# A change to a kernel

A Trainium2 kernel in raw Bass. Each change is traced through the code before it is run; then its result is given, and at the end why.

## The inputs

From the reference program:

~~~python
D_MODEL = 1024
BATCH = 1
SEQ = 512
DEPTH = 1
D_MIX = D_MODEL
ATTN_QK_DIM = 32
ATTN_V_DIM = 2 * ATTN_QK_DIM
N_ATTN_HEADS = (D_MIX // 2) // ATTN_V_DIM
W_ATTN_QK = N_ATTN_HEADS * 2 * ATTN_QK_DIM
W_ATTN = N_ATTN_HEADS * ATTN_V_DIM
ROT_DIM = ATTN_QK_DIM // 4
ROPE_THETA = 500000.0
Q_BLOCK = 128
POS_OFFSET_MAX = 1024
S5_GROUP_CH = 16
S5_STATE = 64
W_S5 = D_MIX - W_ATTN
S5_GROUPS = W_S5 // S5_GROUP_CH
S5_MIN_STEP = 1e-3
S5_MAX_STEP = 1e-1
D_IN_PROJ = 2 * W_ATTN_QK + W_ATTN + W_S5
N_EXPERTS = 32
TOP_K = 4
D_FF = D_MODEL
SWIGLU_ALPHA = 1.702
SWIGLU_LIMIT = 7.0
MOE_BLOCK = 128
RMS_EPS = 1e-6
kernel_name = "hybrid_diffattn_s5_moe_block"
~~~

The reference program's inputs, by name, type and shape:

~~~text
x: float32 [1, 512, 1024]
c: float32 [1, 1024]
positions: int32 [1, 512]
ada_w: float32 [1, 1024, 6144]
ada_b: float32 [1, 6144]
norm1_w: float32 [1, 1024]
w_in: float32 [1, 1024, 2048]
q_norm_w: float32 [1, 32]
k_norm_w: float32 [1, 32]
lambda_q1: float32 [1, 32]
lambda_k1: float32 [1, 32]
lambda_q2: float32 [1, 32]
lambda_k2: float32 [1, 32]
subln_w: float32 [1, 64]
s5_lambda_re: float32 [1, 2, 32, 64]
s5_lambda_im: float32 [1, 2, 32, 64]
s5_log_step: float32 [1, 2, 32]
s5_b_re: float32 [1, 2, 32, 64, 16]
s5_b_im: float32 [1, 2, 32, 64, 16]
s5_cmat_re: float32 [1, 2, 32, 16, 64]
s5_cmat_im: float32 [1, 2, 32, 16, 64]
s5_d: float32 [1, 512]
s5_glu_w: float32 [1, 512, 512]
s5_glu_b: float32 [1, 512]
s5_out_norm_w: float32 [1, 512]
w_out: float32 [1, 1024, 1024]
norm2_w: float32 [1, 1024]
router_w: float32 [1, 1024, 32]
router_b: float32 [1, 32]
mlp1_w: float32 [1, 32, 1024, 2048]
mlp1_b: float32 [1, 32, 2048]
mlp2_w: float32 [1, 32, 1024, 1024]
mlp2_b: float32 [1, 32, 1024]
~~~

## The kernel

This version passes the check below. Parts that the changes do not touch are left out, as marked.

~~~python
import math
from contextlib import ExitStack
import numpy as np
import concourse.bass as bass
from concourse import mybir
F32 = mybir.dt.float32
F32R = mybir.dt.float32r
BF16 = mybir.dt.bfloat16
I32 = mybir.dt.int32
U32 = mybir.dt.uint32
ALU = mybir.AluOpType
ACT = mybir.ActivationFunctionType
AX = mybir.AxisListType
P = 128
KIB = 1024
S, D = 512, 1024
KT = D // P
NT = S // P
HEADS, QK, DV = 8, 32, 64
ROT_HALF = 4
ROPE_THETA = 500000.0
STEPS = 8
POOL_LAGS = (4, 5, 6, 7, 8)
CHUNKS = S // STEPS
GC, NG, NP = 16, 32, 64
DG = 2 * NG
E, TOPK, FF = 32, 4, 1024
MAXB = S * TOPK // P + E
EPS = 1e-6
LAMBDA_INIT = 0.8 - 0.6 * math.exp(0.0)
C1, C2 = 6.28125, 0.0019350051879882812
C3 = 2 * math.pi - C1 - C2
GELU_A, GELU_B = 2 * math.sqrt(2 / math.pi), 0.044715
ADA_CHUNKS = 6 * D // 512
U_CHUNK, Q_CHUNK, K_CHUNK, V_CHUNK = range(ADA_CHUNKS, ADA_CHUNKS + 4)
RING = 3
W1C, W2C = 16, 8
WCH = W1C + W2C
SPLIT = 6
POOL_LOW = (8, 13, 18, 23)
DVE_LOW = tuple(c for c in range(WCH) if c not in POOL_LOW)
UNUSED = 4096.0
SBUF0 = 16512
def bc(ap, axis, n, shape):
    return ap.unsqueeze(axis).to_broadcast(shape)
class Chain:
    def __init__(self, eng, sem):
        self.eng, self.sem, self.n = eng, sem, 0
    def __call__(self, ins):
        self.n += 1
        ins.then_inc(self.sem, 1)
        self.eng.wait_ge(self.sem, self.n)
    def free(self, ins):
        self.n += 1
        ins.then_inc(self.sem, 1)
    def sync(self):
        self.eng.wait_ge(self.sem, self.n)
def program(nc, I, out, stage=99):
    ctx = ExitStack()
    def at(name, kib, shape, dt=F32):
        return nc.alloc_sbuf_tensor_at(name, shape, dt, offset=SBUF0 + int(kib * KIB))
    def sem(name):
        return ctx.enter_context(nc.semaphore(name))
    with ctx:
        A, B, C, DD, EE, FV = 0, 64, 96, 132, 156, 172
        G = 196
# ... lines 67 to 87 left out
        Y = at("s5_y", A, [P, NG, CHUNKS])
# ... lines 89 to 98 left out
        outM = at("out_ops", C, [P, DG, STEPS + 1, GC])
        mod = at("modulation", DD, [P, 6, D])
        uT = at("u_T", DD, [P, 4, S])
        U = at("u_chunks", DD, [P, NG, CHUNKS])
        P2 = at("p2", EE, [P, GC, DG])
        Q2 = at("q2", EE + 4, [P, GC, DG])
        CP = at("cp", EE + 8, [P, DG, GC])
        CQ = at("cq", EE + 12, [P, DG, GC])
        BB = at("b_nat", FV, [DG, 3, NP * GC])
        tB = at("tmp_b", FV, [P, 1024])
        CC = at("c_nat", FV + 12, [P, 8, 3, NP])
        PW = at("powers", FV + 18, [P, 2, STEPS + 1, DG])
        t1 = at("tmp_1", FV + 22.5, [P, 1024])
        quad = at("quad", FV + 26.5, [DG, 4, 2, NP])
        AF = at("a_f", FV + 28.5, [P, 4, DG])
        lam_t = at("lam_tiles", FV + 22.5, [DG, 16, NP])
        kpad = at("kpad", FV, [GC, NG // 2, 15, GC])
        ccol = at("c_col", FV + 29.5, [P, 4, KT])
        lam_in = at("lam_in", FV + 29.625, [P, 4, QK])
        lam_w = at("lam_w", FV + 30.125, [P, 2, QK])
        posi = at("pos_i", FV + 30.5, [P, NT], I32)
        rope_t = at("rope_tmp", FV + 30.5625, [P, 8, NT, ROT_HALF])
        rope_i = at("rope_int", FV + 31.0625, [P, 64], I32)
        lstep = at("log_step", FV + 31.3125, [DG, 2])
        n1w = at("norm1_w", FV + 16, [P, D])
        pool_tmp = at("tmp_pool", FV + 4, [P, DG, GC])
        hT = at("h_T", EE, [P, KT, S])
        catT = at("cat_T", EE, [P, 8, S])
        qkT = at("qk_T", FV, [P, 2, 4, S])
        vv = at("v", FV + 16, [P, NT, 512])
        xt = at("x_tile", G, [P, 2, D])
        stg = at("qk_stage", G, [P, 2, 512])
        sqb = at("qk_square", G + 4, [P, 2, 512])
        ee = at("probs", G, [P, 2, 2, 512])
# ... lines 133 to 141 left out
        def pack(name, shape, dt=F32):
            t = at(name, packed[0], shape, dt)
            packed[0] += -(-int(np.prod(shape[1:])) * (2 if dt == BF16 else 4) // 32) / 32
            assert packed[0] <= DD
            return t
# ... lines 147 to 194 left out
        def raw(c):
            return w1[:, c, :] if c < W1C else w2[:, c - W1C, :]
        bank = [ctx.enter_context(nc.psum_tensor(f"bank{i}", [P, 512], F32)) for i in range(8)]
        dram = {n: nc.dram_tensor(n, sh, F32, kind="Internal").ap() for n, sh in {
# ... lines 199 to 220 left out
        xv = I["x"][0].rearrange("(j i) d -> i j d", i=STEPS)
        ov = out[0].rearrange("(j i) d -> i j d", i=STEPS)
        def ada_bank(n):
            return (0, 1, 3, 4, 5, 6, 7)[n % 7]
        def low_ready(c, b):
            mine, name = (POOL_LOW, "lo_pool") if c in POOL_LOW else (DVE_LOW, "lo_dve")
            return s[name], b * len(mine) + (mine.index(c) + 1)
        @block.sync
        def _(sp):
# ... lines 230 to 238 left out
            def dense(n):
                if n - RING >= ADA_CHUNKS:
                    sp.wait_ge(s["u_mm"], 4)
                elif n >= RING:
                    sp.wait_ge(s["ada_mm"], n - RING + 1)
                src = ada_v[:, :, n * 512:(n + 1) * 512] if n < ADA_CHUNKS else \
                    win_v[:, :, w_in_at[n] * 512:(w_in_at[n] + 1) * 512]
                sp.dma_start(ring[:, n % RING], src).then_inc(ring_sem[n % RING], 16)
            for n in range(V_CHUNK):
                dense(n)
                if n == 0:
                    sp.dma_start(mod[:].rearrange("p a d -> p (a d)"),
                                 I["ada_b"][0].partition_broadcast(P)).then_inc(s["adab_loaded"], 16)
            for half in range(2):
                sp.wait_ge(s["k_ev"], 8 * (half + 1))
                if half == 0:
                    sp.wait_ge(s["ada_mm"], ADA_CHUNKS)
                gsl = slice(half * NG // 2, (half + 1) * NG // 2)
                for i in range(STEPS):
                    sp.dma_start(toep[i * GC:(i + 1) * GC, gsl, :].rearrange("p g (a c) -> p g a c", c=GC),
                                 kpad[:, :, 7 - i:15 - i, :]).then_inc(s["kp_half"], 16)
                if half == 0:
                    sp.wait_ge(s["kp_half"], 16 * STEPS)
            sp.wait_ge(s["inraw_ready"], 1)
            sp.wait_ge(s["outm_ready"], 2)
            sp.dma_start(n1w[:], I["norm1_w"][0].partition_broadcast(P)).then_inc(s["n1w_loaded"], 16)
            for t in range(NT):
                if t >= 2:
                    sp.wait_ge(s["h_tr"], t - 1)
                for k in range(2):
                    sp.dma_start(xt[64 * k:64 * k + 64, t % 2, :], xv[2 * t + k]).then_inc(s[f"x_loaded{t % 2}"], 16)
            dense(V_CHUNK)
            sp.wait_ge(s["u_ev"], 4)
            sp.dma_start(dram["u_rows"].rearrange("(t p) n -> p t n", p=P), uT[:]).then_inc(s["u_stored"], 16)
            sp.wait_ge(s["u_stored"], 16)
            u_v = dram["u_rows"].rearrange("(g c) (i j) -> i c g j", c=GC, i=STEPS)
            for i in range(STEPS):
                sp.dma_start(U[i * GC:(i + 1) * GC], u_v[i]).then_inc(s["u_loaded"], 16)
            if stage < 3:
                sp.wait_ge(s["u_loaded"], 128)
# ... lines 279 to 289 left out
            for i in range(STEPS):
                sp.dma_start(y_v[i], Y[i * GC:(i + 1) * GC]).then_inc(s["y_stored"], 16)
            sp.wait_ge(s["y_stored"], 128)
            sp.dma_start(yT[:], dram["y_rows"].rearrange("(t p) n -> p t n", p=P)).then_inc(s["y_loaded"], 16)
            sp.dma_start(n2w[:], I["norm2_w"][0].partition_broadcast(P)).then_inc(s["n2w_loaded"], 16)
            sp.dma_start(rw[:], I["router_w"][0].rearrange("(k p) n -> p k n", p=P)).then_inc(s["rw_loaded"], 16)
            sp.dma_start(rb[:], I["router_b"][0].partition_broadcast(P)).then_inc(s["rw_loaded"], 16)
            sp.wait_ge(s["pv_mm"], NT * HEADS)
            for q in range(3):
# ... lines 299 to 303 left out
            for t in range(NT):
                if t >= 2:
                    sp.wait_ge(s["x1_ready"], t - 1)
                for k in range(2):
                    sp.dma_start(xr[64 * k:64 * k + 64, t % 2, :], xv[2 * t + k]).then_inc(s[f"xr_loaded{t % 2}"], 16)
                sp.wait_ge(s["x1_ready"], t + 1)
                sp.dma_start(dram["x1_rows"][t * P:(t + 1) * P, :], x1[:, t % 2, :]).then_inc(s[f"x1_stored{t % 2}"], 16)
# ... lines 311 to 324 left out
            def weights(chunks, n):
                e = sp.value_load(load_expert[0:1, bass.ds(n, 1)], min_val=0, max_val=E - 1)
                first = isinstance(n, int) and n == 0
                if not first:
                    last_block = sp.value_load(load_after[0:1, bass.ds(n, 1)], min_val=0, max_val=MAXB - 1)
                for c in chunks:
                    if not first:
                        sp.wait_ge(*low_ready(c, last_block))
                    half, k = c // KT, c % KT
                    src = I["mlp1_w"][0, bass.ds(e, 1), k * P:(k + 1) * P, half * 1024:half * 1024 + 1024] \
                        if c < W1C else I["mlp2_w"][0, bass.ds(e, 1), k * P:(k + 1) * P, :]
                    sp.dma_start(raw(c), src.rearrange("e p n -> (e p) n")).then_inc(w_loaded[c // 2], 16)
# ... lines 337 to 354 left out
        def _(pool):
# ... lines 356 to 369 left out
            ch.sync()
            pool.dma_start(qkw[:, 0], I["q_norm_w"][0].partition_broadcast(P)).then_inc(s["param_loaded"], 16)
            pool.dma_start(qkw[:, 1], I["k_norm_w"][0].partition_broadcast(P)).then_inc(s["param_loaded"], 16)
            pool.dma_start(subw[:], I["subln_w"][0].partition_broadcast(P)).then_inc(s["param_loaded"], 16)
            for i in range(STEPS):
                pool.dma_start(dcol[i * GC:(i + 1) * GC, :], I["s5_d"][0].rearrange("(g c) -> c g", c=GC)).then_inc(s["param_loaded"], 16)
            pool.dma_start(glub[:], I["s5_glu_b"][0].rearrange("(t p) -> p t", p=P)).then_inc(s["param_loaded"], 16)
            pool.dma_start(outw[:], I["s5_out_norm_w"][0].rearrange("(t p) -> p t", p=P)).then_inc(s["param_loaded"], 16)
            pool.wait_ge(s["sg_ready"], 1)
            pool.wait_ge(s["cq_ready"], 2)
            pool.wait_ge(s["act"], 2)
            for l in POOL_LAGS:
                for di, pwr in ((0, l), (1, 8 - l)):
                    g = slice(di * NG, di * NG + NG)
                    pr, pi = (bc(PW[:, q, pwr, g], 2, GC, [P, NG, GC]) for q in range(2))
                    ch(pool.tensor_tensor(outM[:, g, l, :], CP[:, g, :], pr, ALU.mult))
                    ch(pool.tensor_tensor(pool_tmp[:, g, :], CQ[:, g, :], pi, ALU.mult))
                ch(pool.tensor_tensor(outM[:, :, l, :], outM[:, :, l, :], pool_tmp[:], ALU.add))
            pool.nop().then_inc(s["outm_ready"], 1)
            if stage < 4:
                return
            pool.wait_ge(s["s_mm"], 2 * DG // 8)
            def cmul(dst, x, y, n):
                X = [psq[:, q, x:x + n, :] for q in range(2)]
                Yb = [bc(psq[:, q, y, :], 1, n, [P, n, DG]) for q in range(2)]
                T = scan_w[:, 0:n * DG].rearrange("p (n g) -> p n g", g=DG)
                O = [psq[:, q, dst:dst + n, :] for q in range(2)]
                ch(pool.tensor_tensor(O[0], X[0], Yb[0], ALU.mult))
                ch(pool.tensor_tensor(T, X[1], Yb[1], ALU.mult))
                ch(pool.tensor_tensor(O[0], O[0], T, ALU.subtract))
                ch(pool.tensor_tensor(O[1], X[0], Yb[1], ALU.mult))
                ch(pool.tensor_tensor(T, X[1], Yb[0], ALU.mult))
                ch(pool.tensor_tensor(O[1], O[1], T, ALU.add))
# ... lines 403 to 409 left out
            def view(T, di):
                return T[:, di * NG:(di + 1) * NG, :].rearrange("p g (c m) -> p g c m", m=8)
            def step(x1n, x2n, x1p, x2p, are, aim, sub, shape, keep2=True):
                T = [scan_t[:, q, 0:int(np.prod(shape))].rearrange("p (g c) -> p g c", g=NG) for q in range(4)]
# ... lines 414 to 425 left out
            for di, order, back in dirs:
                V1, V2 = view(S1, di), view(S2, di)
                gs_ = slice(di * NG, (di + 1) * NG)
                def pw(q, k, n):
                    return bc(psq[:, q, k, gs_], 2, n, [P, NG, n])
# ... lines 431 to 437 left out
                for m in range(7) if di == 0 else range(7, 0, -1):
# ... lines 439 to 441 left out
                    step(V1[:, :, dst, m], None, V1[:, :, src, end], V2[:, :, src, end],
                         pw(0, k, 7), pw(1, k, 7), None, [NG, 7], keep2=False)
                pool.nop().then_inc(s["scan_done"], 1)
            if stage < 5:
                return
# ... lines 447 to 473 left out
            pool.iota(iotab[:], pattern=[[1, P]], base=0, channel_multiplier=0,
                      allow_small_or_imprecise_dtypes=True).then_inc(s["bias_ready"], 1)
            if stage < 7:
                return
# ... lines 478 to 482 left out
            def low(c, b):
                pool.wait_ge(s["hi_done"], b * WCH + (c + 1))
                hi, lo = w_split[c % SPLIT]
                pool.tensor_tensor(out=lo[:], in0=raw(c), in1=hi[:].bitcast(F32), op=ALU.subtract).then_inc(s["lo_pool"], 1)
            def gather(first):
                pool.wait_ge(s["idx_ready"], first)
                pool.sem_inc(s["pool"], 1)
                pool.indirect_dma_start(out=xs[:], out_offset=None, in_=dram["h2_rows"],
                                        in_offset=bass.IndirectOffsetOnAxis(ap=idx[:, 0:1], axis=0),
                                        bounds_check=last_token).then_inc(s["xs_loaded"], 16)
            gather(1)
            pool.dma_start(ysb[:, 0:E], dram["h2_rows"][0:P, 0:E]).then_inc(s["y2_stored"], 16)
            with pool.Fori(0, n_blocks) as b:
# ... lines 496 to 509 left out
                pool.indirect_dma_start(out=dram["ys_rows"], in_=ysb[:], in_offset=None,
                                        out_offset=bass.IndirectOffsetOnAxis(ap=idx[:, 2:3], axis=0),
                                        bounds_check=last_row, oob_is_err=False).then_inc(s["y2_stored"], 16)
        @block.scalar
        def _(act):
            ch = Chain(act, s["act"])
            act.dma_start(ccol[:, 0, :], I["c"][0].rearrange("(t p) -> p t", p=P)).then_inc(s["c_loaded"], 16)
            for k, n in enumerate(("lambda_q1", "lambda_q2", "lambda_k1", "lambda_k2")):
                act.dma_start(lam_in[:, k], I[n][0].partition_broadcast(P)).then_inc(s["misc_loaded"], 16)
            pos_v = I["positions"][0].rearrange("(j t h) -> h j t", t=NT, h=2)
            for k in range(2):
                act.dma_start(posi[64 * k:64 * k + 64, :], pos_v[k]).then_inc(s["misc_loaded"], 16)
            act.wait_ge(s["c_loaded"], 16)
            act.activation(ccol[:, 1, :], ccol[:, 0, :], ACT.Sigmoid).then_inc(s["lam_e"], 1)
            act.wait_ge(s["ident_ready"], 1)
            act.wait_ge(s["pool"], 7)
# ... lines 526 to 533 left out
            for b in range(2):
                act.activation(P2[:].rearrange("p c g -> p (c g)")[:, 512 * b:512 * b + 512], bank[4 + b][:], ACT.Identity).then_inc(s["bx_ready"], 1)
                act.activation(Q2[:].rearrange("p c g -> p (c g)")[:, 512 * b:512 * b + 512], bank[6 + b][:], ACT.Identity,
                               scale=sgn[:, 0:1]).then_inc(s["bx_ready"], 1)
            act.wait_ge(s["lam_loaded"], 48)
            ch(act.activation(lstep[:, 1:2], lstep[:, 0:1], ACT.Exp))
            act.activation(lam_t[:, 2, :], lam_t[:, 0, :], ACT.Exp, scale=lstep[:, 1:2]).then_inc(s["act_lam"], 1)
            act.wait_ge(s["act_trig"], 1)
            act.activation(lam_t[:, 4:6, :], lam_t[:, 4:6, :], ACT.Sin).then_inc(s["lam_e"], 1)
            act.wait_ge(s["af_psum"], 1)
            act.activation(AF[:].rearrange("p a g -> p (a g)"), bank[2][:, 0:4 * DG], ACT.Identity).then_inc(s["af_ready"], 1)
            act.wait_ge(s["act_rope"], 1)
            act.activation(lamv[:, 2:4], lamv[:, 0:2], ACT.Exp).then_inc(s["act_lam"], 1)
            act.wait_ge(s["act_rope"], 2)
            act.activation(cs[:].rearrange("p a t k -> p (a t k)"), rope_t[:, 0:2].rearrange("p a t k -> p (a t k)"),
                           ACT.Sin).then_inc(s["lam_e"], 1)
            for n in range(DG // 4):
                act.wait_ge(s["in_tr"], n + 1)
                act.activation(inT[:, 4 * n:4 * n + 4, :].rearrange("p g m -> p (g m)"), bank[2 + n % 4][:], ACT.Identity).then_inc(s["in_done"], 1)
            for n in range(NG // 2):
                act.wait_ge(s["k_mm"], n + 1)
                if n == 8:
                    act.wait_ge(s["kp_half"], 16 * STEPS)
                act.activation(kpad[:, 2 * (n % 8):2 * (n % 8) + 2].rearrange("p g a c -> p (g a c)"),
                               bank[6 + n % 2][0:GC, 0:480], ACT.Identity).then_inc(s["k_ev"], 1)
            for t in range(NT):
                act.wait_ge(s[f"x_loaded{t % 2}"], 32 * (t // 2 + 1))
                if t:
                    act.wait_ge(s["rs1"], t)
                for k in range(2):
                    ch.free(act.activation(bank[6 + k][:], xt[:, t % 2, 512 * k:512 * k + 512], ACT.Square,
                                           accum_out=sq_s[:, k:k + 1]))
                ch.sync()
                act.nop().then_inc(s["sq1"], 1)
                act.wait_ge(s["m_sq"], t + 1)
                act.activation(sq_s[:, 3:4], sq_s[:, 2:3], ACT.Sqrt, scale=1.0 / D, bias=sgn[:, 2:3]).then_inc(s["sq1"], 1)
                act.wait_ge(s["h_tr"], t + 1)
                for k in range(2):
                    act.activation(hT[:, 4 * k:4 * k + 4, t * P:(t + 1) * P],
                                   bank[2 * (t % 2) + k][:].rearrange("p (k n) -> p k n", n=P), ACT.Identity).then_inc(s["h_ev"], 1)
            for n in range(4):
                act.wait_ge(s["u_mm"], n + 1)
                act.activation(uT[:, n, :], bank[n][:], ACT.Identity).then_inc(s["u_ev"], 1)
            if stage < 3:
                return
            def qk_rms(n):
                bk = bank[4 + n] if n < 4 else bank[n - 4]
                act.wait_ge(s["q_mm"], n + 1)
                if n >= 2:
                    act.wait_ge(s["q_ss"], n - 1)
                act.activation(sqb[:, n % 2, :], bk[:], ACT.Square).then_inc(s["q_sq"], 1)
                act.wait_ge(s["q_ss"], n + 1)
                act.activation(qk_s[:, 1, :], qk_s[:, 0, :], ACT.Sqrt, scale=1.0 / QK, bias=sgn[:, 2:3]).then_inc(s["q_rt"], 1)
            def qk_out(n):
                act.wait_ge(s["q_tr"], n + 1)
                bk = bank[4 + n] if n < 4 else bank[n - 4]
                act.activation(qkT[:, n // 4, :, (n % 4) * P:(n % 4) * P + P],
                               bk[:].rearrange("p (b n) -> p b n", n=P), ACT.Identity).then_inc(s["q_ev"], 1)
            def scan_inputs(n):
                for k in range(2):
                    act.wait_ge(s["s_mm"], 2 * n + k + 1)
                    act.activation((S1, S2)[k][:, 8 * n:8 * n + 8, :].rearrange("p g j -> p (g j)"),
                                   bank[4 + 2 * (n % 2) + k][:], ACT.Identity).then_inc(s["s_ev"], 1)
            for n in range(8):
                qk_rms(n)
                if n >= 4:
                    scan_inputs(2 * n - 8)
                    scan_inputs(2 * n - 7)
                qk_out(n)
            for n in range(4):
                act.wait_ge(s["q_mm"], 8 + n + 1)
                act.activation(vv[:, n, :], bank[4 + n][:], ACT.Identity).then_inc(s["v_ev"], 1)
            if stage < 4:
                return
            scale = QK ** -0.5
            act.wait_ge(s["q_ev"], 8)
            act.wait_ge(s["pool"], 12)
            def q_masked(t, m):
                act.activation(qm[:, t % 2, m], qkT[:, 0, :, t * P:(t + 1) * P], ACT.Identity,
                               scale=strip[:, m:m + 1]).then_inc(s["qm_ready"], 1)
            for m in range(4):
                q_masked(0, m)
            def probs_out(m):
                act.wait_ge(s["a_tr"], m + 1)
                if m >= 2:
                    act.wait_ge(s["pv_mm"], m - 1)
                act.activation(aT[:, m % 2].rearrange("p k q -> p (k q)"), bank[4 + m % 2][:],
                               ACT.Identity).then_inc(s["a_ev"], 1)
            for n in range(NT * HEADS):
                t, h = n // HEADS, n % HEADS
# ... lines 624 to 643 left out
            for n in range(4):
                act.wait_ge(s["y_mm"], n + 1)
                act.activation(Y[:, 8 * n:8 * n + 8, :].rearrange("p g j -> p (g j)"), bank[n][:], ACT.Identity).then_inc(s["y_ev"], 1)
            act.wait_ge(s["y_gp"], 1)
            act.activation(S2[:, 0:NG, :], S2[:, 0:NG, :], ACT.Sigmoid, scale=GELU_A).then_inc(s["y_sig"], 1)
# ... lines 649 to 653 left out
            for n in range(4):
                act.wait_ge(s["s_act"], n + 1)
                act.activation(sqT[:, n, :], sT[:, n, :], ACT.Square).then_inc(s["s_sq"], 1)
            act.wait_ge(s["n_mm"], 1)
            act.activation(gluw[:, 0, :], bank[0][:], ACT.Sqrt, scale=1.0 / 512, bias=sgn[:, 2:3]).then_inc(s["n_rt"], 1)
            if stage < 6:
                return
            for t in range(NT):
# ... lines 662 to 670 left out
                ch.sync()
                act.nop().then_inc(s["o_sq"], 1)
                act.wait_ge(s["m_rt"], t + 1)
                act.activation(sq_s[:, 11:12], sq_s[:, 10:11], ACT.Sqrt, scale=1.0 / D, bias=sgn[:, 2:3]).then_inc(s["o_sq"], 1)
                act.wait_ge(s["h2_tr"], t + 1)
                for k in range(2):
                    act.activation(h2T[:, 4 * k:4 * k + 4, :].rearrange("p k n -> p (k n)"), bank[4 + k][:],
                                   ACT.Identity).then_inc(s["h2_ev"], 1)
                act.wait_ge(s["lg_ready"], t + 1)
                act.activation(gat[:, t, :], mx8[:, 0:TOPK], ACT.Exp, bias=gs[:, 2:3], accum_out=gs[:, 0:1]).then_inc(s["g_exp"], 1)
# ... lines 681 to 688 left out
            def loaded(b):
                return act.value_load(block_load[0:1, bass.ds(b, 1)], min_val=32, max_val=32 * (E + 1))
            def high(chunks, b, w_in, first=False):
                for c in chunks:
                    if c % 2 == 0 or c == chunks[0]:
                        act.wait_ge(w_loaded[c // 2], w_in)
                    if not first:
                        act.wait_ge(w_used, b * WCH + (c + 1 - SPLIT))
                    act.activation(w_split[c % SPLIT][0][:], raw(c), ACT.Identity).then_inc(s["hi_done"], 1)
            def x_out(k, b2):
                act.wait_ge(s["xs_tr"], b2 + (k + 1))
                act.activation(xT[0][:, 4 * k:4 * k + 4, :].rearrange("p k n -> p (k n)"), bank[7 - k][:],
                               ACT.Identity).then_inc(s["xs_ev"], 1)
            def gate(k, b2):
                act.wait_ge(s["g_min"], b2 + (k + 1))
                act.activation(glu[:, 1 + k, :] if k == 0 else lin[:, 2, :], glu[:, 0, :] if k == 0 else glu[:, 2, :],
                               ACT.Sigmoid, scale=1.702).then_inc(s["g_sg"], 1)
            def act_out(k, b2):
                act.wait_ge(s["act_tr"], b2 + (k + 1))
                act.activation(actT[0][:, 4 * k:4 * k + 4, :].rearrange("p k n -> p (k n)"), bank[6 + k][:],
                               ACT.Identity).then_inc(s["act_ev"], 1)
            high(range(SPLIT), 0, 32, first=True)
            x_out(0, 0)
# ... lines 712 to 731 left out
        def _(dve):
            ch = Chain(dve, s["dve"])
            def tt(o, a, b_, op):
                return dve.tensor_tensor(o, a, b_, op)
# ... lines 736 to 753 left out
            L = [lam_t[:, k, :] for k in range(16)]
# ... lines 755 to 779 left out
            def ada_out(n):
                dve.wait_ge(s["ada_mm"], n + 1)
                tt(modf[:, n * 512:(n + 1) * 512], bank[ada_bank(n)][:], modf[:, n * 512:(n + 1) * 512],
                   ALU.add).then_inc(s["ada_ev"], 1)
# ... lines 784 to 789 left out
            def cmul(dst, x, y, n):
                X = [PW[:, q, x:x + n, :] for q in range(2)]
                Yb = [bc(PW[:, q, y, :], 1, n, [P, n, DG]) for q in range(2)]
                T = t1[:, 0:n * DG].rearrange("p (n g) -> p n g", g=DG)
                O = [PW[:, q, dst:dst + n, :] for q in range(2)]
                ch.free(tt(O[0], X[0], Yb[0], ALU.mult))
                ch(tt(T, X[1], Yb[1], ALU.mult))
                ch(tt(O[0], O[0], T, ALU.subtract))
                ch.free(tt(O[1], X[0], Yb[1], ALU.mult))
                ch(tt(T, X[1], Yb[0], ALU.mult))
                ch(tt(O[1], O[1], T, ALU.add))
# ... lines 801 to 807 left out
            dve.tensor_reduce(lamv[:, 0:2], lam_w[:], AX.X, ALU.add).then_inc(s["act_rope"], 1)
# ... lines 809 to 813 left out
            def flat(k):
                return rope_t[:, k].rearrange("p t k -> p (t k)")
# ... lines 816 to 831 left out
            TG = t1[:].rearrange("p (g c) -> p g c", c=GC)
            TH = tB[:].rearrange("p (g c) -> p g c", c=GC)
# ... lines 834 to 876 left out
            for n in range(8):
# ... lines 878 to 886 left out
                X = stg[:, n % 2, :].rearrange("p (g d) -> p g d", d=QK)
                NGP = 2 * HEADS
# ... lines 889 to 892 left out
                R = sqb[:, n % 2, 0:256].rearrange("p (q g k) -> p q g k", q=4, k=ROT_HALF)
# ... lines 894 to 904 left out
            def o_norm(t):
# ... lines 906 to 916 left out
                O = o_n[:, 0, :].rearrange("p (h d) -> p h d", d=DV)
# ... lines 918 to 947 left out
            T = S2[:, 0:NG, :]
# ... lines 949 to 998 left out
            R = [rt[:, k, :] for k in range(8)]
# ... lines 1000 to 1047 left out
            def slots(v):
                tt(ohs[:], bc(iotab[:], 1, NT * TOPK, [P, NT * TOPK, P]), bc(dslot[:], 2, P, [P, NT * TOPK, P]),
                   ALU.is_equal).then_inc(s["oh_ready"], 1)
                dve.wait_ge(s["oh_ready"], v)
                dve.tensor_scalar(iotab[:], iotab[:], float(P), None, ALU.add).then_inc(s["d_ready"], 1)
            def rows(v):
                dve.wait_ge(s["idx_mm"], v)
                dve.tensor_reduce(idf[:, 0:1], bank[6][:, 0:2], AX.X, ALU.add).then_inc(s["idx_sum"], 1)
                dve.tensor_reduce(idf[:, 1:2], bank[6][:, 0:4], AX.X, ALU.add).then_inc(s["idx_sum"], 1)
                dve.wait_ge(s["idx_sum"], v * 2)
                dve.tensor_scalar(idx[:, 0:1], idf[:, 0:1], 1 / TOPK, None, ALU.mult).then_inc(s["idx_ready"], 1)
            def rows_out():
                dve.tensor_scalar(idx[:, 1:2], idf[:, 1:2], UNUSED, None, ALU.add).then_inc(s["idx_ready"], 1)
            def select(b):
                dve.tensor_copy(selb[:], eye96[:, bass.ds(b, 1)].to_broadcast([96, P])).then_inc(s["sel_ready"], 1)
            def low(chunks, b, first=False):
                for c in chunks:
                    if c in POOL_LOW:
                        continue
                    dve.wait_ge(s["hi_done"], c + 1 if first else b * WCH + (c + 1))
                    hi, lo = w_split[c % SPLIT]
                    tt(lo[:], raw(c), hi[:].bitcast(F32), ALU.subtract).then_inc(s["lo_dve"], 1)
            def x_low(k, b2):
                dve.wait_ge(s["xs_ev"], b2 + (k + 1))
                part = [x[:, 4 * k:4 * k + 4, :].rearrange("p k n -> p (k n)") for x in xT]
                tt(part[1], bank[7 - k][:], part[0].bitcast(F32), ALU.subtract).then_inc(s["x_lo"], 1)
            def act_low(k, b2):
                dve.wait_ge(s["act_ev"], b2 + (k + 1))
                part = [x[:, 4 * k:4 * k + 4, :].rearrange("p k n -> p (k n)") for x in actT]
                tt(part[1], bank[6 + k][:], part[0].bitcast(F32), ALU.subtract).then_inc(s["act_lo"], 1)
            def gate_parts(k):
                z = [bank[2 * k][:].rearrange("p (f two) -> p two f", two=2),
                     bank[2 * k + 1][:].rearrange("p (f two) -> p two f", two=2)]
                return z, glu[:, 0, :] if k == 0 else glu[:, 2, :], lin[:, k, :], glu[:, 1, :] if k == 0 else lin[:, 2, :]
            def gate_min(k, b):
                z, g, l, sg = gate_parts(k)
                dve.wait_ge(w_used, b * WCH + KT * (k + 1))
                for q in range(2):
                    dve.tensor_scalar(g[:, 256 * q:256 * q + 256], z[q][:, 0, :], 7.0, None, ALU.min).then_inc(s["l_a"], 1)
                dve.wait_ge(s["l_a"], b * 8 + (4 * k + 2))
                dve.nop().then_inc(s["g_min"], 1)
            def gated(k, b):
                z, g, l, sg = gate_parts(k)
                for q in range(2):
                    dve.tensor_scalar(l[:, 256 * q:256 * q + 256], z[q][:, 1, :], 7.0, -7.0, ALU.min,
                                      ALU.max).then_inc(s["l_a"], 1)
                dve.wait_ge(s["l_a"], b * 8 + (4 * k + 4))
                dve.scalar_tensor_tensor(l, l, 1.0, g, ALU.add, ALU.mult).then_inc(s["l_b"], 1)
                dve.wait_ge(s["l_b"], b * 2 + (k + 1))
                dve.wait_ge(s["g_sg"], b * 2 + (k + 1))
                tt(l, l, sg, ALU.mult).then_inc(s["act_ready"], 1)
# ... lines 1099 to 1143 left out
        def _(pe):
# ... lines 1145 to 1158 left out
            last.then_inc(s["pe_prep"], 1)
            def ada(n):
                pe.wait_ge(ring_sem[n % RING], 16 * (n // RING + 1))
                if n >= 7:
                    pe.wait_ge(s["ada_ev"], n - 6)
                for k in range(KT):
                    last = mm(bank[ada_bank(n)][:], cbc[:, k, :], ring[:, n % RING, k, :], start=(k == 0), stop=(k == KT - 1))
                last.then_inc(s["ada_mm"], 1)
            pe.wait_ge(s["cbc_ready"], 1)
            pe.wait_ge(s["cq_ready"], 2)
            pe.wait_ge(s["act"], 2)
            ada(0)
            ada(1)
            pe.wait_ge(s["bx_ready"], 4)
            for n in range(2, 4):
                ada(n)
            pe.wait_ge(s["quad_ready"], 1)
            for q in range(4):
                last = tr(bank[2][:, q * DG:(q + 1) * DG], quad[:, q].rearrange("p a b -> p (a b)"), ident[0:DG, 0:DG])
            last.then_inc(s["af_psum"], 1)
            pe.wait_ge(s["af_ready"], 1)
            for n in range(4, ADA_CHUNKS):
                ada(n)
            pe.wait_ge(s["inraw_ready"], 1)
            pe.wait_ge(s["ada_ev"], ADA_CHUNKS)
            for n in range(DG // 4):
                if n >= 4:
                    pe.wait_ge(s["in_done"], n - 3)
                for g in range(4):
                    last = tr(bank[2 + n % 4][:, g * P:(g + 1) * P], inT[:, 4 * n + g, :], ident[:])
                last.then_inc(s["in_tr"], 1)
            pe.wait_ge(s["outm_ready"], 2)
            for n in range(NG // 2):
                if n >= 2:
                    pe.wait_ge(s["k_ev"], n - 1)
                for q in range(2):
                    g = 2 * n + q
                    o = q * 240
                    mm(bank[6 + n % 2][0:GC, o + 112:o + 240], P2[:, :, g],
                       outM[:, g, 0:STEPS, :].rearrange("p l c -> p (l c)"), start=(q == 0), stop=False, skip_group_check=True)
                    last = mm(bank[6 + n % 2][0:GC, o:o + P], P2[:, :, NG + g],
                              outM[:, NG + g, 1:STEPS + 1, :].rearrange("p l c -> p (l c)"), start=False, stop=(q == 1),
                              skip_group_check=True)
                last.then_inc(s["k_mm"], 1)
            pe.wait_ge(s["ada_ev"], ADA_CHUNKS)
            pe.wait_ge(s["in_done"], DG // 4)
            for t in range(NT):
                pe.wait_ge(s["h_ready"], t + 1)
                if t >= 2:
                    pe.wait_ge(s["h_ev"], 2 * (t - 1))
                for k in range(KT):
                    last = tr(bank[2 * (t % 2) + k // 4][:, (k % 4) * P:(k % 4) * P + P], xt[:, t % 2, k * P:(k + 1) * P], ident[:])
                last.then_inc(s["h_tr"], 1)
            pe.wait_ge(s["h_ev"], 2 * NT)
            pe.wait_ge(ring_sem[U_CHUNK % RING], 16 * (U_CHUNK // RING + 1))
            for n in range(4):
                for k in range(KT):
                    last = mm(bank[n][:], ring[:, U_CHUNK % RING, k, n * P:(n + 1) * P], hT[:, k, :],
                              start=(k == 0), stop=(k == KT - 1))
                last.then_inc(s["u_mm"], 1)
            if stage < 3:
                return
            def proj(c, t, bk):
                if t == 0:
                    pe.wait_ge(ring_sem[c % RING], 16 * (c // RING + 1))
                for k in range(KT):
                    last = mm(bk[:], hT[:, k, t * P:(t + 1) * P], ring[:, c % RING, k, :], start=(k == 0), stop=(k == KT - 1))
                last.then_inc(s["q_mm"], 1)
            def qk_tr(n):
                bk = bank[4 + n] if n < 4 else bank[n - 4]
                pe.wait_ge(s["q_n"], n + 1)
                for b in range(4):
                    last = tr(bk[:, b * P:(b + 1) * P], stg[:, n % 2, b * P:(b + 1) * P], ident[:])
                last.then_inc(s["q_tr"], 1)
            pe.wait_ge(s["k_ev"], NG // 2)
            pe.wait_ge(s["sq1"], 2 * NT)
            def chunk_inputs(n):
# ... lines 1236 to 1253 left out
            pe.wait_ge(s["q_ev"], 4)
            pe.wait_ge(s["u_loaded"], 16 * STEPS)
            for n in range(DG // 8):
                chunk_inputs(n)
# ... lines 1258 to 1266 left out
            def scores(n):
                t, h = n // HEADS, n % HEADS
                if n >= 2:
                    pe.wait_ge(s["sc_exp"], 2 * (n - 1))
                if h == 0:
                    pe.wait_ge(s["qm_ready"], 4 * (t + 1))
                for c in range(2):
                    g = 2 * h + c
                    mm(bank[2 * (n % 2) + c][:], qm[:, t % 2, g % 4, g // 4, :], qkT[:, 1, g // 4, :],
                       start=True, stop=True).then_inc(s["sc_mm"], 1)
            def values(n):
                t, h = n // HEADS, n % HEADS
                pe.wait_ge(s["a_ev"], n + 1)
                if h == 0 and t:
                    pe.wait_ge(s["o_copied"], t)
                for k in range(NT):
                    last = mm(bank[6][:, h * DV:(h + 1) * DV], aT[:, n % 2, k, :], vv[:, k, h * DV:(h + 1) * DV],
                              start=(k == 0), stop=(k == NT - 1))
                last.then_inc(s["pv_mm"], 1)
            def o_tr(t):
                pe.wait_ge(s["o_n"], t + 1)
                if t:
                    pe.wait_ge(s["o_ev"], t)
                for k in range(4):
                    last = tr(bank[7][:, k * P:(k + 1) * P], o_n[:, 0, k * P:(k + 1) * P], ident[:])
                last.then_inc(s["o_tr"], 1)
# ... lines 1293 to 1310 left out
            pe.wait_ge(s["scan_done"], 2)
            pe.wait_ge(s["kp_half"], 32 * STEPS)
            pe.wait_ge(s["sc_exp"], 2 * NT * HEADS)
            for n in range(4):
# ... lines 1315 to 1340 left out
            def mix(t):
                if t >= 2:
                    pe.wait_ge(s["x1_ready"], t - 1)
                for k in range(2):
                    for c in range(KT):
                        last = mm(bank[2 * (t % 2) + k][:], catT[:, c, t * P:(t + 1) * P],
                                  wout[:, c, 512 * k:512 * k + 512], start=(c == 0), stop=(c == KT - 1))
                last.then_inc(s["mix_mm"], 1)
# ... lines 1349 to 1382 left out
            def rows(v):
                pe.wait_ge(s["oh_ready"], v)
                for q in range(NT * TOPK):
                    last = mm(bank[6][:, 0:4], ohs[:, q, :], tokid[:, q, :], start=(q == 0), stop=(q == NT * TOPK - 1))
                last.then_inc(s["idx_mm"], 1)
            def split_mm(banks, x, c, w, stop, x_low_ready=None):
                for i, j in ((0, 0), (0, 1), (1, 0)):
                    if i == 1 and x_low_ready is not None:
                        pe.wait_ge(*x_low_ready)
                    for q in range(2):
                        last = mm(banks[q][:], x[i][:, c, :], w[j][:, 512 * q:512 * q + 512], start=False, stop=(stop and i == 1))
                last.then_inc(w_used, 1)
            def x_turn(k, v):
                pe.wait_ge(s["xs_loaded"], v * 16)
                for c in range(4):
                    last = tr(bank[7 - k][:, c * P:(c + 1) * P], xs[:, (4 * k + c) * P:(4 * k + c + 1) * P], ident[:])
                last.then_inc(s["xs_tr"], 1)
            def up(k, b):
                if k == 0:
                    pe.wait_ge(s["sel_ready"], b + 1)
                for q in range(2):
                    mm(bank[2 * k + q][:], selb[:], bcat[:, (2 * k + q) * 512:(2 * k + q + 1) * 512], start=True, stop=False)
                for c in range(KT * k, KT * k + KT):
                    if c == 4:
                        rows(b + 2)
                    pe.wait_ge(*low_ready(c, b))
                    split_mm(bank[2 * k:2 * k + 2], xT, c % KT, w_split[c % SPLIT], c % KT == KT - 1)
            def act_turn(k, b):
                pe.wait_ge(s["act_ready"], b * 2 + (k + 1))
                if k == 0:
                    pe.wait_ge(s["idx_ready"], b * 2 + 4)
                else:
                    pe.wait_ge(s["x_lo"], b * 2 + 3)
                for c in range(4):
                    last = tr(bank[6 + k][:, c * P:(c + 1) * P], lin[:, k, c * P:(c + 1) * P], ident[:])
                last.then_inc(s["act_tr"], 1)
            def down(k, b):
                if k == 0:
                    pe.wait_ge(s["y2_ev"], b * 2 + 2)
                    for q in range(2):
                        mm(bank[4 + q][:], selb[:], bcat[:, 2048 + 512 * q:2560 + 512 * q], start=True, stop=False)
                pe.wait_ge(s["act_ev"], b * 2 + (k + 1))
                for c in range(W1C + 4 * k, W1C + 4 * k + 4):
                    pe.wait_ge(*low_ready(c, b))
                    split_mm(bank[4:6], actT, c - W1C, w_split[c % SPLIT], c == WCH - 1,
                             (s["act_lo"], b * 2 + (k + 1)) if c % 4 == 0 else None)
# ... lines 1429 to 1442 left out
def o_norm_act(act, ch, s, bank, o_n, att_s, qk_s, sgn, catT, t):
    act.wait_ge(s["o_ss"], t + 1)
    act.activation(qk_s[:, 1, 0:8], qk_s[:, 0, 0:8], ACT.Sqrt, scale=1.0 / DV, bias=sgn[:, 2:3]).then_inc(s["o_rt"], 1)
    act.wait_ge(s["o_tr"], t + 1)
    act.activation(catT[:, 0:4, t * P:(t + 1) * P], bank[7][:].rearrange("p (k n) -> p k n", n=P),
                   ACT.Identity).then_inc(s["o_ev"], 1)
NAMES = ["x", "c", "positions", "ada_w", "ada_b", "norm1_w", "w_in", "q_norm_w", "k_norm_w", "lambda_q1", "lambda_k1",
# ... lines 1450 to 1452 left out
def kernel(**inputs):
    from concourse import bacc
    from concourse.bass_utils import run_bass_kernel_spmd
    nc = bacc.Bacc("TRN2", target_bir_lowering=False, num_devices=1)
    arrays = {n: np.ascontiguousarray(inputs[n]) for n in NAMES}
    params = {n: nc.dram_tensor(n, a.shape, mybir.dt.from_np(a.dtype), kind="ExternalInput").ap()
              for n, a in arrays.items()}
    out = nc.dram_tensor("out", (1, S, D), F32, kind="ExternalOutput").ap()
    program(nc, params, out)
    r = run_bass_kernel_spmd(nc, [arrays], core_ids=[0])
    return r.results[0]["out"]
~~~

## The check

Each version is built for the chip and then run in the instruction-level simulator with its race detector on. The run must end, and the outputs must be finite and agree with the reference within bounds. A version can fail by a data race, a semaphore race, a deadlock, NaN or inf, wrong values, a read of memory that it has not written, or a refusal by the build. The simulator fills memory that was never written with NaN and refuses most reads of bytes that still belong to an earlier tile. The race detector takes semaphore waits and drains, with what follows from them, as order. Queue order serves between TensorE's matmuls and transposes, except in the row-tile case below; on another engine it does not order a compute instruction's write after an earlier compute instruction's read, whatever the distance. It also counts as data races, when nothing orders them, two engines on one PSUM bank and 32-partition quadrant, reads included; two matmuls from different row tiles of one tiling mode into one bank and quadrant; and two Pool instructions in which different Q7 cores both read or both write the same 16 partitions, the cores being counted from each operand's start partition. A wait on an engine's compute instruction covers its earlier compute instructions. Most reads of SBUF or PSUM bytes last written under another tensor's name are refused, padding included.

## Change 1, to the kernel above

~~~diff
--- before.py
+++ after.py
@@ -120,7 +120,8 @@
         rope_t = at("rope_tmp", FV + 30.5625, [P, 8, NT, ROT_HALF])
         rope_i = at("rope_int", FV + 31.0625, [P, 64], I32)
         lstep = at("log_step", FV + 31.3125, [DG, 2])
-        n1w = at("norm1_w", FV + 16, [P, D])
+        n1w = at("norm1_w", FV + 15, [P, D])
+        BS = at("b_scaled", FV + 19, [P, GC, DG])
         pool_tmp = at("tmp_pool", FV + 4, [P, DG, GC])
         hT = at("h_T", EE, [P, KT, S])
         catT = at("cat_T", EE, [P, 8, S])
@@ -249,24 +250,28 @@
                 if n == 0:
                     sp.dma_start(mod[:].rearrange("p a d -> p (a d)"),
                                  I["ada_b"][0].partition_broadcast(P)).then_inc(s["adab_loaded"], 16)
-            for half in range(2):
+            sp.wait_ge(s["inraw_ready"], 1)
+            sp.wait_ge(s["outm_ready"], 2)
+            sp.dma_start(n1w[:], I["norm1_w"][0].partition_broadcast(P)).then_inc(s["n1w_loaded"], 16)
+            def x_tile(t):
+                if t >= 2:
+                    sp.wait_ge(s["h_tr"], t - 1)
+                for k in range(2):
+                    sp.dma_start(xt[64 * k:64 * k + 64, t % 2, :], xv[2 * t + k]).then_inc(s[f"x_loaded{t % 2}"], 16)
+            def toeplitz(half):
                 sp.wait_ge(s["k_ev"], 8 * (half + 1))
-                if half == 0:
-                    sp.wait_ge(s["ada_mm"], ADA_CHUNKS)
                 gsl = slice(half * NG // 2, (half + 1) * NG // 2)
                 for i in range(STEPS):
                     sp.dma_start(toep[i * GC:(i + 1) * GC, gsl, :].rearrange("p g (a c) -> p g a c", c=GC),
                                  kpad[:, :, 7 - i:15 - i, :]).then_inc(s["kp_half"], 16)
                 if half == 0:
                     sp.wait_ge(s["kp_half"], 16 * STEPS)
-            sp.wait_ge(s["inraw_ready"], 1)
-            sp.wait_ge(s["outm_ready"], 2)
-            sp.dma_start(n1w[:], I["norm1_w"][0].partition_broadcast(P)).then_inc(s["n1w_loaded"], 16)
-            for t in range(NT):
-                if t >= 2:
-                    sp.wait_ge(s["h_tr"], t - 1)
-                for k in range(2):
-                    sp.dma_start(xt[64 * k:64 * k + 64, t % 2, :], xv[2 * t + k]).then_inc(s[f"x_loaded{t % 2}"], 16)
+            for t in range(3):
+                x_tile(t)
+            sp.wait_ge(s["ada_mm"], ADA_CHUNKS)
+            toeplitz(0)
+            x_tile(3)
+            toeplitz(1)
             dense(V_CHUNK)
             sp.wait_ge(s["u_ev"], 4)
             sp.dma_start(dram["u_rows"].rearrange("(t p) n -> p t n", p=P), uT[:]).then_inc(s["u_stored"], 16)
@@ -385,7 +390,8 @@
                     ch(pool.tensor_tensor(outM[:, g, l, :], CP[:, g, :], pr, ALU.mult))
                     ch(pool.tensor_tensor(pool_tmp[:, g, :], CQ[:, g, :], pi, ALU.mult))
                 ch(pool.tensor_tensor(outM[:, :, l, :], outM[:, :, l, :], pool_tmp[:], ALU.add))
-            pool.nop().then_inc(s["outm_ready"], 1)
+            pool.wait_ge(s["outm_ready"], 1)
+            pool.tensor_copy(BS[:], P2[:]).then_inc(s["outm_ready"], 1)
             if stage < 4:
                 return
             pool.wait_ge(s["s_mm"], 2 * DG // 8)
@@ -550,27 +556,42 @@
             for n in range(DG // 4):
                 act.wait_ge(s["in_tr"], n + 1)
                 act.activation(inT[:, 4 * n:4 * n + 4, :].rearrange("p g m -> p (g m)"), bank[2 + n % 4][:], ACT.Identity).then_inc(s["in_done"], 1)
-            for n in range(NG // 2):
-                act.wait_ge(s["k_mm"], n + 1)
-                if n == 8:
-                    act.wait_ge(s["kp_half"], 16 * STEPS)
-                act.activation(kpad[:, 2 * (n % 8):2 * (n % 8) + 2].rearrange("p g a c -> p (g a c)"),
-                               bank[6 + n % 2][0:GC, 0:480], ACT.Identity).then_inc(s["k_ev"], 1)
-            for t in range(NT):
+            def kernels(first):
+                for n in range(first, first + 4):
+                    act.wait_ge(s["k_mm"], n + 1)
+                    if n == 8:
+                        act.wait_ge(s["kp_half"], 16 * STEPS)
+                    act.activation(kpad[:, 2 * (n % 8):2 * (n % 8) + 2].rearrange("p g a c -> p (g a c)"),
+                                   bank[6 + n % 2][0:GC, 0:480], ACT.Identity).then_inc(s["k_ev"], 1)
+            def x_norm(t):
                 act.wait_ge(s[f"x_loaded{t % 2}"], 32 * (t // 2 + 1))
                 if t:
                     act.wait_ge(s["rs1"], t)
                 for k in range(2):
-                    ch.free(act.activation(bank[6 + k][:], xt[:, t % 2, 512 * k:512 * k + 512], ACT.Square,
+                    ch.free(act.activation(bank[4 + k][:], xt[:, t % 2, 512 * k:512 * k + 512], ACT.Square,
                                            accum_out=sq_s[:, k:k + 1]))
                 ch.sync()
                 act.nop().then_inc(s["sq1"], 1)
                 act.wait_ge(s["m_sq"], t + 1)
                 act.activation(sq_s[:, 3:4], sq_s[:, 2:3], ACT.Sqrt, scale=1.0 / D, bias=sgn[:, 2:3]).then_inc(s["sq1"], 1)
+            def h_out(t):
                 act.wait_ge(s["h_tr"], t + 1)
                 for k in range(2):
                     act.activation(hT[:, 4 * k:4 * k + 4, t * P:(t + 1) * P],
                                    bank[2 * (t % 2) + k][:].rearrange("p (k n) -> p k n", n=P), ACT.Identity).then_inc(s["h_ev"], 1)
+            x_norm(0)
+            kernels(0)
+            x_norm(1)
+            act.wait_ge(s["outm_ready"], 2)
+            h_out(0)
+            kernels(4)
+            x_norm(2)
+            h_out(1)
+            x_norm(3)
+            h_out(2)
+            kernels(8)
+            h_out(3)
+            kernels(12)
             for n in range(4):
                 act.wait_ge(s["u_mm"], n + 1)
                 act.activation(uT[:, n, :], bank[n][:], ACT.Identity).then_inc(s["u_ev"], 1)
@@ -1168,16 +1189,13 @@
             pe.wait_ge(s["cq_ready"], 2)
             pe.wait_ge(s["act"], 2)
             ada(0)
-            ada(1)
-            pe.wait_ge(s["bx_ready"], 4)
-            for n in range(2, 4):
-                ada(n)
             pe.wait_ge(s["quad_ready"], 1)
             for q in range(4):
                 last = tr(bank[2][:, q * DG:(q + 1) * DG], quad[:, q].rearrange("p a b -> p (a b)"), ident[0:DG, 0:DG])
             last.then_inc(s["af_psum"], 1)
-            pe.wait_ge(s["af_ready"], 1)
-            for n in range(4, ADA_CHUNKS):
+            ada(1)
+            pe.wait_ge(s["bx_ready"], 4)
+            for n in range(2, ADA_CHUNKS):
                 ada(n)
             pe.wait_ge(s["inraw_ready"], 1)
             pe.wait_ge(s["ada_ev"], ADA_CHUNKS)
@@ -1188,27 +1206,35 @@
                     last = tr(bank[2 + n % 4][:, g * P:(g + 1) * P], inT[:, 4 * n + g, :], ident[:])
                 last.then_inc(s["in_tr"], 1)
             pe.wait_ge(s["outm_ready"], 2)
-            for n in range(NG // 2):
-                if n >= 2:
-                    pe.wait_ge(s["k_ev"], n - 1)
-                for q in range(2):
-                    g = 2 * n + q
-                    o = q * 240
-                    mm(bank[6 + n % 2][0:GC, o + 112:o + 240], P2[:, :, g],
-                       outM[:, g, 0:STEPS, :].rearrange("p l c -> p (l c)"), start=(q == 0), stop=False, skip_group_check=True)
-                    last = mm(bank[6 + n % 2][0:GC, o:o + P], P2[:, :, NG + g],
-                              outM[:, NG + g, 1:STEPS + 1, :].rearrange("p l c -> p (l c)"), start=False, stop=(q == 1),
-                              skip_group_check=True)
-                last.then_inc(s["k_mm"], 1)
-            pe.wait_ge(s["ada_ev"], ADA_CHUNKS)
-            pe.wait_ge(s["in_done"], DG // 4)
-            for t in range(NT):
+            def kernels(first):
+                for n in range(first, first + 4):
+                    if n >= 2:
+                        pe.wait_ge(s["k_ev"], n - 1)
+                    for q in range(2):
+                        g = 2 * n + q
+                        o = q * 240
+                        mm(bank[6 + n % 2][0:GC, o + 112:o + 240], BS[:, :, g],
+                           outM[:, g, 0:STEPS, :].rearrange("p l c -> p (l c)"), start=(q == 0), stop=False, skip_group_check=True)
+                        last = mm(bank[6 + n % 2][0:GC, o:o + P], BS[:, :, NG + g],
+                                  outM[:, NG + g, 1:STEPS + 1, :].rearrange("p l c -> p (l c)"), start=False, stop=(q == 1),
+                                  skip_group_check=True)
+                    last.then_inc(s["k_mm"], 1)
+            def h_turn(t):
                 pe.wait_ge(s["h_ready"], t + 1)
                 if t >= 2:
                     pe.wait_ge(s["h_ev"], 2 * (t - 1))
                 for k in range(KT):
                     last = tr(bank[2 * (t % 2) + k // 4][:, (k % 4) * P:(k % 4) * P + P], xt[:, t % 2, k * P:(k + 1) * P], ident[:])
                 last.then_inc(s["h_tr"], 1)
+            kernels(0)
+            pe.wait_ge(s["in_done"], DG // 4)
+            h_turn(0)
+            kernels(4)
+            h_turn(1)
+            h_turn(2)
+            kernels(8)
+            h_turn(3)
+            kernels(12)
             pe.wait_ge(s["h_ev"], 2 * NT)
             pe.wait_ge(ring_sem[U_CHUNK % RING], 16 * (U_CHUNK // RING + 1))
             for n in range(4):
~~~

### Trace

1. The diff, hunk by hunk.
 - Tensors: `n1w` moves from FV+16 to FV+15. New `BS`, [128, 16, 64] F32 (4 KiB), sits at FV+19.
 - SP: the `n1w` load and x tiles 0 to 2 go ahead of `toeplitz(0)`, x tile 3 between the two halves. The `ada_mm` wait now stands after x tile 2, right before `toeplitz(0)`.
 - Pool: the nop becomes a wait on `outm_ready` 1 plus a copy P2 to BS carrying the increment.
 - ACT: kernel evacuation, `x_norm` and `h_out` are interleaved. Squares go to banks 4 and 5 instead of 6 and 7. A wait on `outm_ready` 2 is added.
 - PE, first hunk: the quad transposes into bank 2 move ahead of `ada(1)`, and the `af_ready` wait goes.
 - PE, second hunk: kernels read `BS`, and `kernels` and `h_turn` are interleaved.

2. Space, by KiB after FV: `kpad` is 16·15·16·4 = 15360 bytes, so 0 to 15. `n1w` is 15 to 19, `BS` 19 to 23, `xt` starts at 24. These are disjoint. `CC` takes 12 to 18, `PW` 18 to 22.5, `t1` 22.5 to 26.5. `n1w` thus covers part of `CC` and `PW`, and `BS` covers the rest of `PW` plus half a KiB of `t1`. The SP load waits for `inraw_ready` 1 and `outm_ready` 2, and the Pool products that read `PW` are each waited by `ch`. DVE's last uses of `PW` and `t1` are left out (834 to 876). Later `qkT` and `vv` cover `n1w` and `BS`, but PE waits `k_ev` 16 and the h tiles are finished before projection.

3. Is the Pool copy legal and ordered? SBUF to SBUF F32 suits GpSimd. `pool.wait_ge(s["outm_ready"], 1)` precedes Pool's own increment, so with a total of 2 only the other increment can meet it. That increment is in the left-out DVE lines. The preceding Pool product is waited by `ch`, so different Q7 cores raise no question. PE reads `BS` only after `outm_ready` 2, carried by the copy itself. The first read has its writer under the same name.

4. Does `hT` (EE to EE+16) overwrite P2, Q2, CP and CQ too soon? `h_out(0)` follows `act.wait_ge(s["outm_ready"], 2)`, covering the Pool copy of P2 and the products from CP and CQ. PE now reads `BS`, so it no longer needs P2. That answers the question for the printed readers.

5. SP: do early x loads lose the `ada_mm` wait? `V_CHUNK` is 15, so `dense(14)` has already waited `ada_mm` 14 − 3 + 1 = 12. The wait before `toeplitz(0)` is redundant.

6. PE: quad moved. Ada banks are 0, 1, 3, 4, 5, 6, 7, never 2, so ada chunks do not overwrite AF's source. Bank 2 is next written by `in_tr` n=0, after `inraw_ready`. Whether that implies `af_ready` lies in DVE's left-out lines. Whether DVE reaches `quad_ready` without `ada_out(1)` is also unseen, so no deadlock is claimed there.

7. Run of the interleaving.
 - PE: K0–3, h0, K4–7, h1, h2, K8–11, h3, K12–15.
 - ACT: x0, K0–3, x1, h0 out, K4–7, x2, h1 out, x3, h2 out, K8–11, h3 out, K12–15.
 - K2 needs `k_ev` 1, K3 needs 2; ACT supplies them. x tile 2 needs `h_tr` 1, given after K3. K7 needs `k_ev` 6, which ACT gives after h0 out. `toeplitz(0)` needs `k_ev` 8, then x tile 3 needs `h_tr` 2; both come before x3. `h_turn(2)` needs `h_ready` 3 from x2 and `h_ev` 2. K10 needs `k_ev` 9, given after h2 out, whose `h_tr` 3 precedes K8. K8's evacuation waits `kp_half` 128. The last, K15, needs `k_ev` 14. No printed cycle.

8. Banks between engines. `h_turn` uses 0 and 1 for even t, 2 and 3 for odd t. `ada_ev` 12 and `in_done` 16 precede h0; `h_ev` 2 and 4 precede h2 and h3. Kernels own 6 and 7. Squares in 4 and 5 follow ACT's wait for `in_tr` 16, so no PE write is outstanding there. DVE's ada reads of 4 and 5 are covered, because PE waited `ada_ev` 12 before `in_tr`.

9. What about ACT against itself in banks 4 and 5? The evacuation reads `bank[2 + n % 4][:]` and increments `in_done`. n=14 reads bank 4 (`in_done` 15), n=15 reads bank 5 (`in_done` 16). The next ACT work is `x_norm(0)`: a wait for `x_loaded0` 32, no `rs1` wait as t=0, then `act.activation(bank[4 + k][:], ...)`, writing bank 4 and then bank 5. That is a write after an earlier read on ACT, which queue order does not settle for the detector.

10. Search for a wait that covers it. ACT's last evacuation wait is `in_tr` 16. PE's n=15 transpose had waited `in_done` 15 − 3 = 12, which covers reads n=0 to 11 only. The n=14 read is number 15 and n=15 is number 16. `x_loaded0` comes from SP, which has waited `ada_mm`, `inraw_ready` and `outm_ready` 2; its printed waits contain no `in_done`. PE raises neither of the last two and waits for `outm_ready` only after its `in_tr` loop. Pool's part of `outm_ready` waits for no evacuation either. `pe.wait_ge(s["in_done"], DG // 4)` stands on PE after `kernels(0)`, later than this write. `ch.sync()` follows the squares. ACT's new `outm_ready` wait comes after `x_norm(1)`. Only a left-out DVE wait on `in_done` before its `outm_ready` could help, and PE's bank order gives no sign of one.

11. Was this ordered before? The squares used banks 6 and 7, last read by kernel evacuations. SP waited `k_ev` 16 in the second half before loading x, so `x_loaded0` covered those reads. Moving x loads ahead and changing banks removes that chain and puts no printed one in its place.

12. Later squares: `x_norm(1)` writes the same banks after `ch.sync()` on the first squares. The final use of banks 4 and 5 by projection waits `sq1` 8. Only the first square pair is exposed.

13. Weighing: the unordered bank 4 and 5 write after read is present on every schedule under the printed waits, and is met at the first x tile. Numbers would likely be right, since ACT is in order, so the detector should be what objects. The unseen `quad_ready` order and DVE's use of `t1` are only possibilities. The forecast is a data race.

Verdict before the run: it fails with a data race (chance of passing: 13 in 100).

### Result

The version failed with a data race.

~~~text
RaceCondition: Single-core race (core 0)
WRITE(x_tile_111) without proper synchronization with prior op READ(rope_tmp_101) which is Activation instruction #22, but this WRITE is only synchronized with Activation instructions through #21. The current op is SDMA packets on HWDGE queue of SP (qSPDynamicHW) engines 0,1,2,3,4,5,6,7,8,9,10,11,12,13,14,15 (#28 on engine 0).
Prior Instruction I-1711 : ACT Activation wait:S[act_rope]>=2 out=[dt.float32@rope_52_set:[[32, 128], [1, 32]]] in=[dt.float32@rope_tmp_101_set:[[128, 128], [1, 32]], 0, 1, 0] func=ActivationFunctionType.Sin  update:S[lam_e]++1
Current Instruction I-228 :  SP DMACopy out=[dt.float32@x_tile_111_set+1024:[[2048, 64], [1, 1024]]] in=[dt.float32@x_set+2048:[[8192, 64], [1, 1024]]] queue=qSPDynamicHW mode=Copy oob_is_err=True cce_op=AluOpType.bypass single_packet=False ant_dge_precooked=False  update:S[x_loaded1]+=16
~~~

## Trying a fix

The message names the load of `xt` slot 1, `xv[2]`, against ACT's `Sin` read of `rope_t`. From `G` = 196 KiB, slot 1 spans 200 to 204; `rope_t` starts at `FV` + 30.5625 = 202.5625 and takes half a KiB. SP is ordered through Activation #21 only; the `Sin` is #22. Before the change, `k_ev` 16 preceded every x load and covered it. Moving `x_tile` ahead of `toeplitz` left `ada_mm`, `inraw_ready` and `outm_ready`, which do not. The same loss leaves step 10's first squares in banks 4 and 5 unordered. One ACT count after both the `Sin` and the last `inT` evacuation would serve for both. `in_done` 16 is that count; placed on SP before the loads, it also reaches ACT through `x_loaded0`. The `lam_e` total, 3 in the printed lines, covers the `Sin` but not the evacuations.

~~~diff
--- before.py
+++ after.py
@@ -253,4 +253,5 @@
             sp.wait_ge(s["inraw_ready"], 1)
             sp.wait_ge(s["outm_ready"], 2)
+            sp.wait_ge(s["in_done"], DG // 4)
             sp.dma_start(n1w[:], I["norm1_w"][0].partition_broadcast(P)).then_inc(s["n1w_loaded"], 16)
             def x_tile(t):
~~~

`in_done` 16 covers ACT's `Sin` and all evacuation reads, so the x loads and, through `x_loaded0`, the first squares become ordered. No cycle appears: the sixteen evacuations need PE's transposes, `ada_ev` 12 and `inraw_ready`, but no x tile, and SP has already issued the chunks that PE needs. Kernels and x tiles stay interleaved. What remains are uses in left-out DVE lines of the bytes under `BS` or bank 2, which the first fault may have hidden. Passing is likelier than not. Chance of passing: 77 in 100.

The patched version failed with a data race.

~~~text
RaceCondition: Single-core race (core 0)
WRITE(qk_T_109) without proper synchronization with prior op READ(kpad_96) that updates kp_half to 144, but this WRITE only waited on kp_half >= 128. The prior op is SDMA packets on HWDGE queue of SP (qSPDynamicHW) engines 0,1,2,3,4,5,6,7,8,9,10,11,12,13,14,15 (#42 on engine 0).
Prior Instruction I-249 :  SP DMACopy wait:S[k_ev]>=16 out=[dt.float32@toeplitz_64_set+2048:[[4096, 16], [128, 16], [1, 128]]] in=[dt.float32@kpad_96_set+112:[[3840, 16], [240, 16], [1, 128]]] queue=qSPDynamicHW mode=Copy oob_is_err=True cce_op=AluOpType.bypass single_packet=False ant_dge_precooked=False  update:S[kp_half]+=16
Current Instruction I-1835 : ACT Activation wait:S[q_tr]>=1 out=[dt.float32@qk_T_109_set:[[4096, 128], [512, 4], [1, 128]]] in=[dt.float32@bank4_set:[[512, 128], [1, 512]], 0, 1, 0] func=ActivationFunctionType.Identity  update:S[q_ev]++1
~~~

### A second try, on top of the first

The first fault is gone; another that it hid now shows. ACT's first `qkT` write, at `FV`, overwrites `kpad` while the ninth Toeplitz copy, which takes `kp_half` from 128 to 144, may still read it. ACT's last count is the 128 taken at `n == 8`. `k_ev` 16 only starts the second eight copies. Before the change, the x loads followed both halves on SP's queue, and within a ring a later write comes after earlier reads, so `x_loaded` covered those reads. With `toeplitz(1)` moved behind `x_tile(3)`, no x load follows it. PE's printed `kp_half` wait for 256 comes long after this write. ACT, the writer, must therefore wait for both halves, 32 · `STEPS` = 256, before its `qkT` writes. A wait ahead of its q and k loop covers all eight of them.

~~~diff
--- before.py
+++ after.py
@@ -617,4 +617,5 @@
                     act.activation((S1, S2)[k][:, 8 * n:8 * n + 8, :].rearrange("p g j -> p (g j)"),
                                    bank[4 + 2 * (n % 2) + k][:], ACT.Identity).then_inc(s["s_ev"], 1)
+            act.wait_ge(s["kp_half"], 32 * STEPS)
             for n in range(8):
                 qk_rms(n)
~~~

Sixteen copies of 16 give exactly 256, a full total that no partial set of copies can reach, so every `kpad` read is ordered before `qkT`. ACT has raised all sixteen `k_ev` and all four `u_ev` before this wait, and the copies need nothing later, so no cycle forms. `vv` starts at `FV` + 16, past `kpad`. The remaining risk is a left-out reader or writer that also leaned on x loads following `toeplitz(1)`; the printed lines show none. Chance of passing: 83 in 100.

The patched version passed the check.

The pass confirms both waits together: the second run lost the `rope_t` race and the last run the `kpad` one. The bank pair was never reported, so its cure is not proven alone. The patched version was not run on a chip. The patch cures both faults; `in_done` 16 gives up overlap of the `n1w` load and x tiles 0 and 1 with the evacuations. The `kp_half` wait could follow `qk_rms(0)`, since `qk_out(0)` writes first.

## Why change 1 failed

The check takes semaphore waits, with what follows from them, as order, and a wait on an engine's compute instruction covers its earlier compute instructions. Before the change `k_ev` gave that cover for the reads under `xt`. The second rule is the ring's: a later packet's write comes after an earlier packet's read, so a completed x load vouched for `kpad` reads queued before it, never for ones queued after.

On a chip the missing order is real, since the Trainium skill's architecture overview calls unsynchronised access to the same memory a hazard. Whether the load would actually beat the Sin depends on timing, not run.

The trace in hindsight. The outcome was reached by a wrong cause. Step 9's bank 4 and 5 squares decided it; the message names `xt` over `rope_t`. Step 11 found the lost `k_ev` chain but applied it only to banks. Step 2 placed `xt` at FV + 24 yet compared it only with `kpad`, `n1w` and `BS`, and step 5 asked only about `ada_mm`. Step 2 also weighed `qkT` only against `n1w` and `BS`: it covers `kpad` as well, which the second run reported.

False: step 13, that the bank pair "is met at the first x tile": the run stopped at a load of x tile 1, and no run reported the pair.

The bank race stays unreported and likely, resting partly on left-out DVE lines. In the patched version SP waits for `in_done` 16 before loading x, and `x_loaded0` carries that order to `x_norm(0)`. Step 6's doubts rested on left-out lines; the pass leaves no deadlock there in the simulator.

To carry over. When a DMA load is moved ahead of a wait, list every tensor that overlaps its destination bytes, slot by slot, and find for each engine's last reader or writer of them a remaining wait that covers it. When it also moves ahead of other DMAs of its queue, look for later writers that relied on its completion to cover their reads.
